# Reordering of the split-precision matmuls that open each mixer layer and the dense feed-forward, with waits on the high halves first

A Trainium2 kernel in raw Bass, reviewed for correctness before it was run.

## The reference

~~~python
import jax, jax.numpy as jnp
from jax import lax
import numpy as np
D_MODEL = 1024
BATCH = 1
SEQ = 256
DEPTH = 2
CTX_LEN = 256
GRID_W = 64
N_HEADS = 8
N_KV_HEADS = 2
HEAD_DIM = 64
ATTN_W = N_HEADS * HEAD_DIM
KV_W = N_KV_HEADS * HEAD_DIM
CONV_W = D_MODEL - ATTN_W
MIX_W = ATTN_W + CONV_W
IN_W = ATTN_W + 2 * KV_W + 2 * CONV_W
CONV_K = 31
D_FF = 2816
N_EXPERTS = 8
TOP_K = 2
Q_BLOCK = 128
ROPE_THETA = 10000.0
EPS = 1e-6
kernel_name = "hybrid_attn_conformer_moe_prefix_dit"
def rmsnorm(x, g):
    xf = x.astype(jnp.float32)
    y = xf * lax.rsqrt(jnp.mean(xf * xf, axis=-1, keepdims=True) + EPS)
    return (y * g.astype(jnp.float32)).astype(x.dtype)
def layernorm(x, g, b):
    xf = x.astype(jnp.float32)
    mu = jnp.mean(xf, axis=-1, keepdims=True)
    var = jnp.mean(jnp.square(xf - mu), axis=-1, keepdims=True)
    y = (xf - mu) * lax.rsqrt(var + EPS)
    return (y * g.astype(jnp.float32) + b.astype(jnp.float32)).astype(x.dtype)
def rope_tables(n_tokens):
    rows = n_tokens // GRID_W
    row = jnp.repeat(jnp.arange(rows), GRID_W).astype(jnp.float32)
    col = jnp.tile(jnp.arange(GRID_W), rows).astype(jnp.float32)
    half = HEAD_DIM // 2
    inv = ROPE_THETA ** (-jnp.arange(0, half, 2, dtype=jnp.float32) / half)
    ang = jnp.concatenate([row[:, None] * inv, col[:, None] * inv], axis=-1)
    return jnp.cos(ang), jnp.sin(ang)
def apply_rope(x, cos, sin):
    xf = x.astype(jnp.float32).reshape(*x.shape[:-1], HEAD_DIM // 2, 2)
    x0, x1 = xf[..., 0], xf[..., 1]
    c = cos[None, :, None, :]
    s = sin[None, :, None, :]
    out = jnp.stack([x0 * c - x1 * s, x0 * s + x1 * c], axis=-1)
    return out.reshape(x.shape).astype(x.dtype)
def gqa(q, k, v):
    B, L = q.shape[:2]
    G = N_HEADS // N_KV_HEADS
    qg = q.reshape(B, L, N_KV_HEADS, G, HEAD_DIM)
    s = jnp.einsum('bqkgd,bskd->bkgqs', qg, k, preferred_element_type=jnp.float32) * (HEAD_DIM ** -0.5)
    p = jax.nn.softmax(s, axis=-1).astype(v.dtype)
    o = jnp.einsum('bkgqs,bskd->bqkgd', p, v)
    return o.reshape(B, L, ATTN_W)
def blocked_gqa(q, k, v):
    B, S = q.shape[:2]
    nb = S // Q_BLOCK
    qb = q.reshape(B, nb, Q_BLOCK, N_HEADS, HEAD_DIM).swapaxes(0, 1)
    o = lax.map(lambda qi: gqa(qi, k, v), qb)
    return o.swapaxes(0, 1).reshape(B, S, ATTN_W)
def conformer_conv(u, w_dw, b_dw, ln_g, ln_b):
    a, g = jnp.split(u, 2, axis=-1)
    y = a * jax.nn.sigmoid(g)
    y = lax.conv_general_dilated(
        y, w_dw[:, None, :].astype(y.dtype), window_strides=(1,),
        padding=[(CONV_K // 2, CONV_K // 2)],
        dimension_numbers=('NWC', 'WIO', 'NWC'), feature_group_count=CONV_W) + b_dw
    return jax.nn.silu(layernorm(y, ln_g, ln_b))
def split_heads(z, n):
    return z.reshape(*z.shape[:2], n, HEAD_DIM)
def mixer(h_lat, h_ctx, cos, sin, w_in, q_g, k_g, w_dw, b_dw, ln_g, ln_b, w_out, ctx_out):
    cuts = [ATTN_W, ATTN_W + KV_W, ATTN_W + 2 * KV_W]
    q, k, v, u = jnp.split(h_lat @ w_in, cuts, axis=-1)
    if ctx_out:
        qc, kc, vc, uc = jnp.split(h_ctx @ w_in, cuts, axis=-1)
    else:
        kc, vc = jnp.split(h_ctx @ w_in[:, ATTN_W:ATTN_W + 2 * KV_W], 2, axis=-1)
    q = apply_rope(rmsnorm(split_heads(q, N_HEADS), q_g), cos, sin)
    k = apply_rope(rmsnorm(split_heads(k, N_KV_HEADS), k_g), cos, sin)
    kc = rmsnorm(split_heads(kc, N_KV_HEADS), k_g)
    vc = split_heads(vc, N_KV_HEADS)
    k_all = jnp.concatenate([k, kc], axis=1)
    v_all = jnp.concatenate([split_heads(v, N_KV_HEADS), vc], axis=1)
    a_lat = blocked_gqa(q, k_all, v_all)
    c_lat = conformer_conv(u, w_dw, b_dw, ln_g, ln_b)
    o_lat = jnp.concatenate([a_lat, c_lat], axis=-1) @ w_out
    if not ctx_out:
        return o_lat, None
    qc = rmsnorm(split_heads(qc, N_HEADS), q_g)
    a_ctx = gqa(qc, kc, vc)
    c_ctx_out = conformer_conv(uc, w_dw, b_dw, ln_g, ln_b)
    o_ctx = jnp.concatenate([a_ctx, c_ctx_out], axis=-1) @ w_out
    return o_lat, o_ctx
def swiglu(h, w1, w3, w2):
    return (jax.nn.silu(h @ w1) * (h @ w3)) @ w2
def moe_swiglu(h, w_r, b_r, w1, w3, w2):
    B, L, D = h.shape
    hf = h.reshape(B * L, D)
    logits = (hf @ w_r).astype(jnp.float32) + b_r.astype(jnp.float32)
    top_v, top_i = lax.top_k(logits, TOP_K)
    gates = jax.nn.softmax(top_v, axis=-1)
    combine = jnp.sum(jax.nn.one_hot(top_i, N_EXPERTS, dtype=jnp.float32) * gates[..., None], axis=-2)
    combine = combine.astype(h.dtype)
    out = jnp.zeros_like(hf)
    for e in range(N_EXPERTS):
        out = out + combine[:, e:e + 1] * swiglu(hf, w1[e], w3[e], w2[e])
    return out.reshape(B, L, D)
def modulation(cvec, w_ada, b_ada):
    return jnp.split(jax.nn.silu(cvec) @ w_ada + b_ada, 6, axis=-1)
def setup_inputs(seed: int = 0) -> dict:
    key = jax.random.key(seed)
    ks = jax.random.split(key, 32)
    f32 = jnp.float32
    n_dense = (DEPTH + 1) // 2
    n_moe = DEPTH // 2
    def nrm(k, shape, scale):
        return jax.random.normal(k, shape, f32) * scale
    return dict(
        x=nrm(ks[0], (BATCH, SEQ, D_MODEL), 1.0),
        c=nrm(ks[1], (BATCH, D_MODEL), 1.0),
        ctx=nrm(ks[2], (BATCH, CTX_LEN, D_MODEL), 1.0),
        c_ctx=nrm(ks[3], (D_MODEL,), 1.0),
        w_ada=nrm(ks[4], (DEPTH, D_MODEL, 6 * D_MODEL), D_MODEL ** -0.5),
        b_ada=nrm(ks[5], (DEPTH, 6 * D_MODEL), 0.01),
        norm1_g=1.0 + nrm(ks[6], (DEPTH, D_MODEL), 0.01),
        w_in=nrm(ks[7], (DEPTH, D_MODEL, IN_W), D_MODEL ** -0.5),
        q_norm_g=1.0 + nrm(ks[8], (DEPTH, HEAD_DIM), 0.01),
        k_norm_g=1.0 + nrm(ks[9], (DEPTH, HEAD_DIM), 0.01),
        dw_w=nrm(ks[10], (DEPTH, CONV_K, CONV_W), CONV_K ** -0.5),
        dw_b=nrm(ks[11], (DEPTH, CONV_W), 0.01),
        conv_ln_g=1.0 + nrm(ks[12], (DEPTH, CONV_W), 0.01),
        conv_ln_b=nrm(ks[13], (DEPTH, CONV_W), 0.01),
        w_out=nrm(ks[14], (DEPTH, MIX_W, D_MODEL), MIX_W ** -0.5),
        norm2_g=1.0 + nrm(ks[15], (DEPTH, D_MODEL), 0.01),
        ffn_w1=nrm(ks[16], (n_dense, D_MODEL, D_FF), D_MODEL ** -0.5),
        ffn_w3=nrm(ks[17], (n_dense, D_MODEL, D_FF), D_MODEL ** -0.5),
        ffn_w2=nrm(ks[18], (n_dense, D_FF, D_MODEL), D_FF ** -0.5),
        router_w=nrm(ks[19], (n_moe, D_MODEL, N_EXPERTS), D_MODEL ** -0.5),
        router_b=nrm(ks[20], (n_moe, N_EXPERTS), 0.01),
        exp_w1=nrm(ks[21], (n_moe, N_EXPERTS, D_MODEL, D_FF), D_MODEL ** -0.5),
        exp_w3=nrm(ks[22], (n_moe, N_EXPERTS, D_MODEL, D_FF), D_MODEL ** -0.5),
        exp_w2=nrm(ks[23], (n_moe, N_EXPERTS, D_FF, D_MODEL), D_FF ** -0.5),
        final_g=1.0 + nrm(ks[24], (D_MODEL,), 0.01),
    )
def reference(x, c, ctx, c_ctx, w_ada, b_ada, norm1_g, w_in, q_norm_g, k_norm_g, dw_w, dw_b,
              conv_ln_g, conv_ln_b, w_out, norm2_g, ffn_w1, ffn_w3, ffn_w2, router_w, router_b,
              exp_w1, exp_w3, exp_w2, final_g):
    cos, sin = rope_tables(x.shape[1])
    xc = ctx
    for l in range(DEPTH):
        last = l == DEPTH - 1
        sh1, sc1, g1, sh2, sc2, g2 = [m[:, None, :] for m in modulation(c, w_ada[l], b_ada[l])]
        csh1, csc1, cg1, csh2, csc2, cg2 = modulation(c_ctx, w_ada[l], b_ada[l])
        h_lat = rmsnorm(x, norm1_g[l]) * (1.0 + sc1) + sh1
        h_ctx = rmsnorm(xc, norm1_g[l]) * (1.0 + csc1) + csh1
        o_lat, o_ctx = mixer(h_lat, h_ctx, cos, sin, w_in[l], q_norm_g[l], k_norm_g[l],
                             dw_w[l], dw_b[l], conv_ln_g[l], conv_ln_b[l], w_out[l], not last)
        x = x + g1 * o_lat
        h_lat = rmsnorm(x, norm2_g[l]) * (1.0 + sc2) + sh2
        if l % 2 == 0:
            i = l // 2
            f_lat = swiglu(h_lat, ffn_w1[i], ffn_w3[i], ffn_w2[i])
        else:
            i = l // 2
            f_lat = moe_swiglu(h_lat, router_w[i], router_b[i], exp_w1[i], exp_w3[i], exp_w2[i])
        if not last:
            xc = xc + cg1 * o_ctx
            h_ctx = rmsnorm(xc, norm2_g[l]) * (1.0 + csc2) + csh2
            if l % 2 == 0:
                f_ctx = swiglu(h_ctx, ffn_w1[i], ffn_w3[i], ffn_w2[i])
            else:
                f_ctx = moe_swiglu(h_ctx, router_w[i], router_b[i], exp_w1[i], exp_w3[i], exp_w2[i])
            xc = xc + cg2 * f_ctx
        x = x + g2 * f_lat
    return rmsnorm(x, final_g)
_drawn_inputs = setup_inputs
def setup_inputs(seed=0):
    import zlib
    import numpy as np
    out = dict(_drawn_inputs(seed))
    spreads = {}
    factors = {'norm1_g': 8.0,
     'q_norm_g': 8.0,
     'k_norm_g': 8.0,
     'dw_b': 8.0,
     'conv_ln_g': 4.259,
     'conv_ln_b': 5.171,
     'router_b': 30.343,
     'final_g': 32.361,
     'norm2_g': 3.202}
    for name, (base, spread) in spreads.items():
        noise = np.random.default_rng([zlib.crc32(name.encode()), seed]).standard_normal(out[name].shape)
        drawn = base * np.exp(spread * noise) if base else spread * noise
        out[name] = __import__('jax').numpy.asarray(drawn.astype(out[name].dtype))
    for name, factor in factors.items():
        out[name] = (out[name] * factor).astype(out[name].dtype)
    return out
~~~

## The kernel before

This version passed the check below.

Parts that the change does not touch are left out, as marked.

~~~python
from contextlib import ExitStack
import concourse.bass as bass
from concourse import mybir
ALU = mybir.AluOpType
ACT = mybir.ActivationFunctionType
F32 = mybir.dt.float32
F32R = mybir.dt.float32r
AX = mybir.AxisListType.X
P = 128
D = 1024
KT = D // P
S = 256
TT = 2 * S
HD = 64
NQ = 512
NC = 4
INW = 1792
TAPS = 31
PAD = TAPS // 2
FF = 2816
NF = FF // P
NE = 8
EPS = 1e-6
C = 128
ROUNDS = -(-S // C)
BIG = 1000.0
SLOTS = 5
SLOT = 2 * 3 * D
OFF = [s * SLOT for s in range(SLOTS)]
TAIL = OFF[4] + SLOT
RING = TAIL + 3 * D
MOE0 = 56
STAGE = SLOTS - 1
LN_MEAN = [[7, 8, 9, 10], [2, 2, 2, 2]]
LN_SUB = [12, 3]
LN_VAR = [15, 7]
TAPS_AT_UNIT = [[7, 8], [8, 9], [9, 9], [8, 9]]
TAPS_AT_HEAD = [10, 11, 8, 11, 7, 0]
TAPS_AT_PAIR = 6
IN_TILES = 14
V_TILE = 8
MOD_TURNS = [(0, 0), (0, 1), (0, 2), (1, 1), (1, 2), (1, 0)]
MOD_PIECES = [(l, b, n) for l, b in MOD_TURNS for n in ([0, 3, 1, 2] if (l, b) == (1, 0) else range(4))]
QK_ORDER = [4, 0, 1, 2, 3]
TILE_ORDER = [list(range(IN_TILES)), [0, 1, 2, 3, 8, 4, 5, 6, 7, 9, 10, 11, 12, 13]]
LAYER = IN_TILES + KT
DIAGONALS = [(0, k) for k in range(TAPS)] + [(1, k) for k in range(TAPS - 10, TAPS)]
UNIT_DONE_AT = [[2, 4, 6, 8], [2, 4, 7, 9]]
UNIT = 2048
RAW = 11
HIS = 5
CH = 6
TILES = [4, 4, 4, 4, 4, 2]
NG = NE * CH
# ... lines 55 to 74 left out
H_UNIT, Y_UNIT, UNITS = unit_numbers()
CONSTS = ["ident", "mean_d", "mean_head", "mean_conv", "rot", "halves", "before", "ones"]
SEL = 8
FIRST = SEL + 2 * P
COS = SEL + len(CONSTS) * P
SIN = COS + S
IOTA = SIN + S
REV = IOTA + ROUNDS * C
NCONST = REV + NE
def backbone(nc, t, out):
    with ExitStack() as ctx:
        def sb(name, cols, rows=P):
            return ctx.enter_context(nc.sbuf_tensor(name, [rows, cols], F32))
        def sem(name):
            return ctx.enter_context(nc.semaphore(name))
# ... lines 90 to 123 left out
        row_at = ctx.enter_context(nc.sbuf_tensor("row_of_choice", [P, 4], mybir.dt.uint32))
        rows_kept = nc.dram_tensor("expert_rows", [(NE - 1) * C, D], F32, kind="Internal").ap()
        most = ctx.enter_context(nc.sbuf_tensor("most_tokens_of_an_expert", [P, 1], mybir.dt.int32))
        bank = [ctx.enter_context(nc.psum_tensor(f"bank{i}", [P, 512], F32)) for i in range(8)]
# ... lines 128 to 187 left out
        mix_hi = [[slot_r[3 - k // 4 * 2][:, 4096 + k % 4 * TT:4096 + (k % 4 + 1) * TT] for k in range(KT)],
                  [scr_r[:, k * TT + S:(k + 1) * TT] for k in range(KT)]]
        x_lo = [hT_r[:, k * TT:(k + 1) * TT] for k in range(KT)]
        cdiag = [scr[:, o + 1792 + i * P:o + 1792 + (i + 1) * P] for i in range(4)] + \
                [acc[i // 2][:, S + i % 2 * P:S + (i % 2 + 1) * P] for i in range(8)]
# ... lines 193 to 202 left out
        L = [{n: sem(f"{n}_{l}") for n in names} | once for l in range(2)]
# ... lines 204 to 207 left out
        f_mm, f_silu, a_ready, y_mm, x2 = sem("f_mm"), sem("f_silu"), sem("a_ready"), sem("y_mm"), sem("x2")
        hi_ready, lo_ready, y_part = sem("hi_ready"), sem("lo_ready"), sem("y_part")
        tok_mm, tok_ready, lg_mm, dm_ready, ed_ready, mask_ready, pos_mm, pos_ready = (
            sem(n) for n in ["tok_mm", "tok_ready", "lg_mm", "dm_ready", "ed_ready", "mask_ready",
# ... lines 212 to 221 left out
        xf, sqf, sumf, rootf, invf, outn, stored = (
            sem(n) for n in ["xf", "sqf", "sumf", "rootf", "invf", "outn", "stored"])
        mx_mm, mx_hi, mx_lo, hx_hi, hx_lo, h_ctx = (sem(n) for n in ["mx_mm", "mx_hi", "mx_lo", "hx_hi", "hx_lo", "h_ctx"])
        first_tap, q_root, q_inv, vT_ready = (
            sem(n) for n in ["first_tap", "q_root", "q_inv", "vT_ready"])
# ... lines 227 to 234 left out
        fills, slot_of = [], []
        def slot(n, k, w, at=0, halves=False):
            s = slot_of[n]
            a = at if halves else OFF[s] + at
            return (slot_r[s] if halves else ring)[:, a:a + k * w].rearrange("p (k n) -> p k n", k=k)
        def fill(parts, free, s):
            n = len(fills)
            slot_of.append(s)
            fills.append(([(slot(n, k, w, at), src) for k, w, at, src in parts], free))
            return n
        F = [{"ada": {}, "u": [], "wo": []}, {"ada": {}, "u": [], "wo": []}]
# ... lines 246 to 248 left out
        def units(l, i, s):
            F[l]["u"].append(fill([(KT, 256, 0, k_major(t["w_in"][l], 768 + 256 * i, 1024 + 256 * i)),
                                   (KT, 256, KT * 256, k_major(t["w_in"][l], 1280 + 256 * i, 1536 + 256 * i))],
                                  (mx_mm, 4 * i + 4) if l == 0 else (mx_mm, 2 * IN_TILES) if i else (L[1]["wo_mm"], 4), s))
        def heads(l, s_qkv):
            F[l]["qkv"] = fill([(KT, 768, 0, k_major(t["w_in"][l], 0, 768))],
                               (mx_mm, IN_TILES * (l + 1)), s_qkv)
        def out_projection(l, i, s):
            F[l]["wo"].append(fill([(KT, 512, 0, k_major(t["w_out"][l], 512 * i, 512 * i + 512))],
# ... lines 258 to 291 left out
        out_projection(1, 1, 1)
        assert len(fills) == MOE0
        level = [0] * SLOTS
        landed = []
        freed = []
        last = {}
        for n, (parts, free) in enumerate(fills):
            sl = slot_of[n]
            level[sl] += 16 * len(parts)
            landed.append(level[sl])
            if n == F[1]["wo"][1]:
                freed.append((mx_mm, IN_TILES + 5))
            elif sl == STAGE and sl in last and last[sl] < F[0]["w2"][0] < n:
                freed.append((f_mm, 2 * NF))
# ... lines 306 to 310 left out
        stage = slot_r[STAGE]
        h_hi = [stage[:, k * TT:(k + 1) * TT] for k in range(KT)]
        h_lo = [hT_r[:, k * TT:(k + 1) * TT] for k in range(KT)]
        piece_hi = [stage[:, 4096 + i * D:4096 + (i + 1) * D].rearrange("p (k n) -> p k n", k=KT) for i in range(2)]
        f2_hi = [slot_r[0][:, 4096 + i * D:4096 + (i + 1) * D] for i in range(2)]
        def piece_head(h):
            return f2_hi[h % 2].rearrange("p (k n) -> p k n", k=KT) if h in (2, 3) else piece_hi[h % 2]
        a_hi = [slot_r[1][:, 4096 + i * TT:4096 + (i + 1) * TT] for i in range(2)]
        a_lo = [scr_r[:, i * TT:(i + 1) * TT] for i in range(16)] + \
               [tail_r[:, i * TT:(i + 1) * TT] for i in range(6)]
        def piece(h, halves=False):
            n, half = divmod(h, 2)
            return slot(F[0]["w13"][n // 2], KT, 256, half * KT * 256, halves)[:, :, (n % 2) * P:(n % 2 + 1) * P]
        def f2_row(n, halves=False):
            return slot(F[0]["w2"][n // 2], 2, D, 0, halves)[:, n % 2, :]
        def piece_count(h):
            return h + 1 if h < 4 else KT + h + 1
        def h_count(k):
            return 5 + k
        def second_count(n, a):
            return KT + 2 * NF + 2 * n + 1 + a
        def mixer_tile(g, halves=False):
            l, i = divmod(g, LAYER)
            if i >= IN_TILES:
                j = i - IN_TILES
# ... lines 336 to 342 left out
            return slot(F[l]["qkv"], KT, 768, 0, halves)[:, :, at:at + P]
        def mixer_hi(g):
            l, i = divmod(g, LAYER)
            if l == 0:
                if i < IN_TILES:
# ... lines 348 to 380 left out
        TAP_STEPS = [4 * (TAPS - 1), 3 * (TAPS - 1) - 10]
        DIAG_AT_TILE = 5
        DIAG_AT_HEAD = [4, 4, 4, 4, 3, 1, 1]
# ... lines 384 to 400 left out
        MISC_MM, MISC_BEFORE = misc_steps()
# ... lines 402 to 416 left out
        def rounds(eng, body, end):
# ... lines 418 to 421 left out
            with eng.If(n > C):
                end(0, False)
                body(1)
                end(1, True)
            with eng.Else():
                end(0, True)
        block = ctx.enter_context(nc.Block())
        @block.sync
# ... lines 430 to 482 left out
        def _(pe):
# ... lines 484 to 516 left out
            def turn_first(n):
                pe.wait_ge(mod_row, n + 1)
                for j in range(4):
                    at = 32 * (4 * n + j)
                    i = mm(bank[7][:, at:at + 2], mrow0[n][:, j * P:(j + 1) * P], con[:, 0:2], start=True, stop=True)
                if n == 3:
                    i.then_inc(mod_t, 1)
# ... lines 524 to 536 left out
                pe.wait_ge(mod_row, turn + 4)
                pe.wait_ge(mod_done, turn)
                for n in range(4):
                    i = pe.transpose(bank[7][:, n * P:(n + 1) * P], mrow[turn % 2][:, n * P:(n + 1) * P], ident)
                i.then_inc(mod_t, 1)
            def norm_stat(sq, src, k, T):
                pe.wait_ge(sq, k + 1)
                for b in range(T // P):
                    i = mm(bank[4][32 * b:32 * b + 32, 0:P], const("mean_d")[:, 0:32], src[:, k, b * P:(b + 1) * P],
                           start=(k == 0), stop=(k == KT - 1))
                if k == KT - 1:
                    i.then_inc(norm_mm, 1)
            def norm_broadcast(number, T, ps=bank[5]):
                pe.wait_ge(norm_inv, number)
                for b in range(T // P):
                    i = mm(ps[:, b * P:(b + 1) * P], ident[0:T // 4, 32 * b:32 * b + 1].to_broadcast([T // 4, P]),
                           rstd[0:T // 4, 0:P], start=True, stop=True)
                i.then_inc(norm_spread, 1)
            for l in range(2):
                m = L[l]
                ns = len(segs[l])
                TQ = ns * S
                if l == 0:
                    for k in range(KT):
                        norm_stat(m["sq1"], hv, k, TT)
                    pe.wait_ge(silu_ready, 2)
                    pe.wait_ge(xt_even, 4)
                    pe.wait_ge(xt_odd, 4)
                    first_modulation(0)
                    norm_broadcast(1, TT)
                    first_modulation(1)
                    vectors_turned()
                    turn_first(0)
                    first_modulation(2)
                    turn_first(1)
                    first_modulation(3)
                    turn_first(2)
                    turn_first(3)
                else:
                    norm_broadcast(4, TT)
                def split_product(ps, i_, k, x, T):
                    hi, lo = mixer_hi(LAYER * l + i_)[:, k, :], mixer_tile(LAYER * l + i_, True)[:, k, :]
                    mm(ps, hi, x[l][k][:, 0:T], start=(k == 0), stop=False)
                    mm(ps, hi, x_lo[k][:, 0:T], start=False, stop=False)
                    return mm(ps, lo, x[l][k][:, 0:T], start=False, stop=(k == KT - 1))
                def split_tile(i_, ps, T):
                    pe.wait_ge(mx_lo, LAYER * l + i_ + 1)
                    for k in range(KT):
                        i = split_product(ps[:, 0:T], i_, k, x_hi, T)
                    i.then_inc(mx_mm, 1)
                def values_turned():
                    pe.wait_ge(vT_ready, l + 1)
                    for n in range(4):
                        i = pe.transpose(bank[4][:, n * P:(n + 1) * P], kswap[:, n * P:(n + 1) * P], ident)
                    i.then_inc(m["v_mm"], 1)
                def conv_taps(a, b):
                    for n in range(a, b):
                        c, k = DIAGONALS[n]
                        pe.wait_ge(m["glu"], c + 1)
                        pe.wait_ge(m["cd_ready"], n + 1)
                        mm(bank[7 - c][:, 0:S], cdiag[n % 12], ypad[:, c, 0, k:k + S],
                           start=(n in (0, TAPS)), stop=(k == TAPS - 1)).then_inc(m["cd_mm"], 1)
                if l == 0:
                    pe.wait_ge(mx_lo, 2)
                    for k in range(KT):
                        pe.wait_ge(hx_lo, k + 1)
                        for w in range(2):
                            i = split_product(bank[2 * w][:, :], w, k, x_hi, TT)
                            if k == KT - 1:
                                i.then_inc(mx_mm, 1)
                    modulate(0, 1, 0)
                    for w in range(2, V_TILE):
                        c, half = divmod(w, 2)
                        if c >= 2:
                            pe.wait_ge(m["glu"], c - 1)
                        split_tile(w, bank[2 * half + c % 2], TT)
                        modulate(0, 1 + (w - 1) // 4, (w - 1) % 4)
                        if w == 6:
                            turn_modulation(0, 1)
                else:
                    pe.wait_ge(mx_lo, LAYER + 4)
                    for k in range(KT):
                        pe.wait_ge(hx_lo, 2 * KT + k + 1)
                        for w in range(4):
                            i = split_product(bank[2 * (w % 2) + w // 2][:, 0:S], w, k, x_hi, S)
                            if k == KT - 1:
                                i.then_inc(mx_mm, 1)
                    split_tile(4, bank[4], TT)
                    for w in range(4, V_TILE):
                        c, half = divmod(w, 2)
                        pe.wait_ge(m["glu"], c - 1)
                        split_tile(w + 1, bank[2 * half + c % 2], S)
                        if w == 4:
                            values_turned()
                        conv_taps(DIAG_AT_TILE * (w - 4), DIAG_AT_TILE * (w - 3))
                if l == 0:
                    pe.wait_ge(rest_in, 16)
                def rotate(at, ps):
                    if at:
                        pe.wait_ge(m["qk_raw"], at + 1)
                    else:
                        pe.wait_ge(m["qk_norm"], l + 1)
                    mm(ps[:, 0:S], const("rot"), qn[QK_ORDER[at]][:, 0:S],
                       start=True, stop=True).then_inc(m["qk_rot"], 1)
                for i_ in range(7):
                    if l == 0 and i_ == 0:
                        split_tile(V_TILE, bank[4], TT)
                    if i_ < 5:
                        j = QK_ORDER[i_]
                        T = TQ if j < 4 else TT
                        if i_ >= 2:
                            pe.wait_ge(m["qk_sq"], i_ - 1)
                            pe.wait_ge(m["qk_raw"], i_ - 1)
                        else:
                            pe.wait_ge(m["glu"], 3 + i_)
                        split_tile(V_TILE + 1 + i_, bank[i_ % 2], T)
                    if l == 0 and i_ == 0:
                        values_turned()
                    at = i_ - 1
                    if 0 <= at < 5:
                        pe.wait_ge(m["qk_sq"], at + 1)
                        if at == 0:
                            i = mm(bank[2][:, :], const("mean_head"), tmpA[0][:, :], start=True, stop=True)
                        else:
                            if at >= 2:
                                pe.wait_ge(q_root, 4 * l + at - 1)
                            for b in range(TQ // P):
                                q0 = 8 * QK_ORDER[at] + 2 * b
                                i = mm(bank[3][:, q0:q0 + 2], tmpA[at % 2][:, b * P:(b + 1) * P],
                                       const("mean_head")[:, 0:P:HD], start=True, stop=True)
                        i.then_inc(m["qk_stat"], 1)
                    if l == 0 and i_ == 5:
# ... lines 669 to 676 left out
                    if i_ == 4:
                        pe.wait_ge(m["root"], 2)
                        pe.wait_ge(m["roped"], 1)
                        mm(bank[2][:, :], const("halves"), qn[4], start=True, stop=True).then_inc(m["ks_mm"], 1)
                    if l == 0 and i_ == 0:
                        modulate(0, 2, 3)
# ... lines 683 to 700 left out
                U = pairs(l)
# ... lines 702 to 704 left out
                def score(p):
# ... lines 706 to 712 left out
                    for hh in range(2):
                        key = qn[4] if c // 2 == hh else kswap
                        i = mm(bank[2 * (p % 2) + hh][:, 0:TT - k0 * P], qn[c][HD * hh:HD * hh + HD, q0:q0 + P],
                               key[HD * hh:HD * hh + HD, k0 * P:TT], start=True, stop=True)
                    i.then_inc(m["sc_mm"], 1)
                score(0)
                for st in range(len(U) + 2):
                    if st + 1 < len(U):
                        score(st + 1)
                    if st == 0:
# ... lines 723 to 727 left out
                    p = st - 1
                    if 0 <= p < len(U):
                        nk = 4 - U[p][2]
                        for hh in range(2):
# ... lines 732 to 756 left out
                    p = st - 2
                    if 0 <= p < len(U):
                        c, qt, k0, sg = U[p]
                        kv = c // 2
                        nk = 4 - k0
                        pe.wait_ge(m["pt_ready"], 2 * p + 2)
                        if p % 2 == 0 and p:
                            pe.wait_ge(m["o_ready"], p // 2)
                        for kt in range(nk):
                            for hh in range(2):
                                i = mm(bank[6][HD * hh:HD * hh + HD, qt * P:(qt + 1) * P],
                                       vtok[:, k0 + kt, kv * HD:(kv + 1) * HD],
                                       probT[2 * (p % 2) + hh][:, kt * P:(kt + 1) * P],
                                       start=(kt == 0), stop=(kt == nk - 1))
                        i.then_inc(m["pv_mm"], 1)
                pe.wait_ge(m["exp_done"], 2 * len(U))
                pe.wait_ge(m["pt_ready"], 2 * len(U))
                pe.wait_ge(m["o_ready"], len(U) // 2)
                if l == 0:
                    modulate(1, 0, 0)
                def split_pair(j, ks):
                    for k in ks:
                        if j == 0:
                            pe.wait_ge(hx_lo, 2 * KT * l + KT + k + 1)
                        for d in range(2):
                            i = split_product(bank[j + d][:, 0:TQ], IN_TILES + j + d, k, mix_hi, TQ)
                            if k == KT - 1:
                                i.then_inc(m["wo_mm"], 1)
                norm_broadcast(3 * l + 2, TQ, bank[7])
                for j in (0, 2):
                    pe.wait_ge(mx_lo, LAYER * l + IN_TILES + j + 2)
                    split_pair(j, range(NC))
                for j in (0, 2):
                    split_pair(j, range(NC, KT))
                for j in range(4, KT):
                    pe.wait_ge(m["x1"], ns * (j - 3))
                    pe.wait_ge(mx_lo, LAYER * l + IN_TILES + j + 1)
                    for k in range(KT):
                        i = split_product(bank[j % 4][:, 0:TQ], IN_TILES + j, k, mix_hi, TQ)
                    i.then_inc(m["wo_mm"], 1)
                for k in range(KT):
                    norm_stat(m["sq2"], sq2, k, TQ)
                if l == 0:
                    modulate(1, 0, 3)
                norm_broadcast(3 * l + 3, TQ)
                if l == 0:
                    modulate(1, 0, 1)
                    modulate(1, 0, 2)
                if l == 0:
                    pe.wait_ge(lo_ready, piece_count(1))
                    for k in range(KT):
                        pe.wait_ge(lo_ready, h_count(k))
                        for half in range(2):
                            b = bank[2 * half][:, :]
                            hi, lo = piece_hi[half][:, k, :], piece(half, True)[:, k, :]
                            mm(b, hi, h_hi[k], start=(k == 0), stop=False)
                            mm(b, hi, h_lo[k], start=False, stop=False)
                            i = mm(b, lo, h_hi[k], start=False, stop=(k == KT - 1))
                            if k == KT - 1:
                                i.then_inc(f_mm, 1)
                    for n in range(1, NF):
                        if n == 3:
                            turn_modulation(1, 0)
                        if n >= 2:
                            pe.wait_ge(a_ready, n - 1)
                        for half in range(2):
                            h = 2 * n + half
                            b = bank[2 * half + n % 2][:, :]
                            pe.wait_ge(lo_ready, piece_count(h))
                            for k in range(KT):
                                hi, lo = piece_head(h)[:, k, :], piece(h, True)[:, k, :]
                                mm(b, hi, h_hi[k], start=(k == 0), stop=False)
                                mm(b, hi, h_lo[k], start=False, stop=False)
                                i = mm(b, lo, h_hi[k], start=False, stop=(k == KT - 1))
                            i.then_inc(f_mm, 1)
                    def second_row(n, d):
                        b = bank[(d + 4) % 8][:, :]
                        hi = f2_hi[n % 2][:, d * P:(d + 1) * P]
                        lo = f2_row(n, True)[:, d * P:(d + 1) * P]
                        mm(b, hi, a_hi[n % 2], start=(n == 0), stop=False)
                        mm(b, hi, a_lo[n], start=False, stop=False)
                        return mm(b, lo, a_hi[n % 2], start=False, stop=(n == NF - 1))
                    for n in range(NF - 2):
                        pe.wait_ge(lo_ready, second_count(n, 1))
                        for d in range(KT):
                            if n == 0 and d == 4:
                                pe.wait_ge(a_ready, NF)
                            i = second_row(n, d)
                        i.then_inc(y_part, 1)
                    pe.wait_ge(lo_ready, second_count(NF - 2, 1))
                    for d in range(4):
                        second_row(NF - 2, d)
                    pe.wait_ge(lo_ready, second_count(NF - 1, 1))
                    for d in range(KT):
                        second_row(NF - 1, d).then_inc(y_mm, 1)
                        if d < 4:
                            second_row(NF - 2, d + 4)
                    for d in range(KT):
                        norm_stat(L[1]["sq1"], hv, d, TT)
            pe.wait_ge(vec_in, 16 * 2)
            for k in range(KT):
                if k < 6:
                    pe.wait_ge(L[1]["h2_ready"], k + 1)
# ... lines 860 to 876 left out
            mask = [small[:, 0:NE], small[:, NE:2 * NE]]
            mm(bank[5][:, 0:NE], const("before"), mask[0], start=True, stop=True)
            mm(bank[5][:, NE:2 * NE], const("before"), mask[1], start=True, stop=False)
            mm(bank[5][:, NE:2 * NE], const("ones"), mask[0], start=False, stop=True).then_inc(pos_mm, 1)
            mm(bank[4][:, 0:NE], const("ones"), mask[0], start=True, stop=False)
            mm(bank[4][:, 0:NE], const("ones"), mask[1], start=False, stop=True).then_inc(pos_mm, 1)
            def bank_free(key):
                by_act, by_dve = MISC_BEFORE[key]
# ... lines 885 to 913 left out
            def scatter(r, pr):
# ... lines 915 to 918 left out
                to = selT[:, n * P:(n + 1) * P]
                mm(ps, to, y_hi[:, half * 512:(half + 1) * 512], start=True, stop=False)
                mm(ps, to, y_lo[:, half * 512:(half + 1) * 512], start=False, stop=True).then_inc(misc_mm, 1)
            def residual_rows(pr):
                half, n = divmod(pr, 2)
# ... lines 924 to 928 left out
            def gate_rows(half):
                bank_free(("gate", half))
                for c in range(4):
                    i = mm(bank[7][:, c * P:(c + 1) * P],
                           mods[1][:, 40 + 4 * half + c, 0:1].to_broadcast([P, P]), ident, start=True, stop=True)
                i.then_inc(misc_mm, 1)
            def experts(r):
# ... lines 936 to 940 left out
                def unit_first(g, m, part):
                    e, j = divmod(g, CH)
                    v = UNITS * r + H_UNIT[g, m, part]
                    kk = KT // halves(j)
                    hi = hi_unit(v).rearrange("p (k n) -> p k n", k=kk)
                    lo = lo_unit(v).rearrange("p (k n) -> p k n", k=kk)
                    ps = bank[2 * (g % 2) + m][0:C, 0:TILES[j] * P]
                    pe.wait_ge(unit_lo, v + 1)
                    for q in range(kk):
                        k = part * kk + q
                        mm(ps, xg_hi[place(e)][:, k, :], hi[:, q, :], start=(k == 0), stop=False)
                        mm(ps, xg_lo[place(e)][:, k, :], hi[:, q, :], start=False, stop=False)
                        i = mm(ps, xg_hi[place(e)][:, k, :], lo[:, q, :], start=False, stop=(k == KT - 1))
                    i.then_inc(unit_done, 1)
                def second(g):
# ... lines 956 to 959 left out
                    for part in range(halves(j)):
# ... lines 961 to 968 left out
                        v = UNITS * r + Y_UNIT[g, part]
                        hi = hi_unit(v).rearrange("p (q n) -> p q n", q=2)
                        lo = lo_unit(v).rearrange("p (q n) -> p q n", q=2)
                        pe.wait_ge(unit_lo, v + 1)
                        for i_ in range(2):
                            q = 2 * part + i_
                            a, z = j == 0 and q == 0, j == CH - 1 and q == 1
                            for d in range(2):
                                ps = bank[4 + d][0:C, :]
                                cols = slice(d * 512, (d + 1) * 512)
                                mm(ps, aT_hi[:, q, :], hi[:, i_, cols], start=a, stop=False)
                                mm(ps, aT_lo[:, q, :], hi[:, i_, cols], start=False, stop=False)
                                i = mm(ps, aT_hi[:, q, :], lo[:, i_, cols], start=False, stop=z)
                        i.then_inc(unit_done, 1)
                def rows_at(e, pr):
# ... lines 984 to 1028 left out
        def _(act):
# ... lines 1030 to 1072 left out
            def mixer_halves(l, i):
                if l == 0 and i < IN_TILES:
                    if i >= 3:
                        act.wait_ge(mx_mm, i - 2)
                elif l == 0:
                    act.wait_ge(mx_mm, IN_TILES)
                    act.wait_ge(mod_t, 5)
                    if i >= IN_TILES + 4:
                        act.wait_ge(L[0]["wo_mm"], i - IN_TILES - 3)
                elif i < IN_TILES:
                    if i >= 5:
                        act.wait_ge(mx_mm, IN_TILES + (i - 4 if i < 9 else i - 3))
                else:
                    act.wait_ge(mx_mm, IN_TILES + 4 if i < IN_TILES + 4 else 2 * IN_TILES)
                w = TILE_ORDER[l][i] if i < IN_TILES else i
                if w in (0, 4):
# ... lines 1089 to 1091 left out
                if w in (IN_TILES, IN_TILES + 4):
                    arrived(act, F[l]["wo"][(w - IN_TILES) // 4])
                f(mixer_hi(LAYER * l + i), mixer_tile(LAYER * l + i), ACT.Copy).then_inc(mx_hi, 1)
            def shift_halves():
                for c in range(KT):
# ... lines 1097 to 1101 left out
                    act.wait_ge(h_ctx, c + 1)
                    f(x_hi[0][c], hv[:, c, :], ACT.Copy).then_inc(hx_hi, 1)
                    if c == 0:
                        mixer_halves(0, 0)
                        mixer_halves(0, 1)
            def next_shift_halves():
                for c in range(KT):
# ... lines 1109 to 1114 left out
                    if c == 0:
                        act.wait_ge(h_ctx, KT + KT // 2 + 1)
                    f(x_hi[1][c], hv[:, c, :], ACT.Copy).then_inc(hx_hi, 1)
            def shift(m, l, which, done, ready):
                for c in range(6 if l else KT):
# ... lines 1120 to 1125 left out
                    if l == 0:
                        act.wait_ge(m[ready], c + 1)
                        act.wait_ge(h_ctx, KT + c // 2 + 1)
                        f(h_hi[c], hv[:, c, :], ACT.Copy).then_inc(hi_ready, 1)
            def piece_halves(h):
                if h >= 4:
                    act.wait_ge(f_mm, h - 1)
                if h % 4 == 0:
                    arrived(act, F[0]["w13"][h // 4])
                f(piece_head(h), piece(h), ACT.Copy).then_inc(hi_ready, 1)
            def second_halves(n):
                if n >= 2:
                    act.wait_ge(y_part, n - 1)
                if n % 2 == 0:
                    arrived(act, F[0]["w2"][n // 2])
                f(f2_hi[n % 2], f2_row(n), ACT.Copy).then_inc(hi_ready, 1)
                act.wait_ge(a_ready, n + 1)
                f(a_hi[n % 2], aT[n], ACT.Copy).then_inc(hi_ready, 1)
            def split_hi(v, end=UNITS):
                if v < end:
# ... lines 1146 to 1149 left out
            for l in range(2):
                m = L[l]
                ns = len(segs[l])
                TQ = ns * S
                if l == 0:
# ... lines 1155 to 1189 left out
                for c in range(NC):
                    act.wait_ge(mx_mm, IN_TILES * l + UNIT_DONE_AT[l][c])
                    if c >= 2:
                        act.wait_ge(m["glu"], c - 1)
# ... lines 1194 to 1200 left out
                    elif c == 1:
# ... lines 1202 to 1207 left out
                        conv_diagonals(5, 8)
                        act.wait_ge(mx_mm, IN_TILES + 5)
                        f(kswap, bank[4][:, :], ACT.Copy).then_inc(vT_ready, 1)
                        conv_diagonals(8, 12)
# ... lines 1212 to 1224 left out
                if l == 0:
                    act.wait_ge(mx_mm, V_TILE + 1)
                    f(kswap, bank[4][:, :], ACT.Copy).then_inc(vT_ready, 1)
                for st in range(6):
                    if st < 5:
                        j = QK_ORDER[st]
                        T = TQ if j < 4 else TT
                        act.wait_ge(mx_mm, IN_TILES * l + V_TILE + 2 + st)
                        if st >= 2:
                            act.wait_ge(m["qk_stat"], st - 1)
# ... lines 1235 to 1267 left out
                U = pairs(l)
                act.wait_ge(m["roped"], 4)
                for st in range(len(U) + 3):
                    p = st - 3
                    if 0 <= p < len(U) and p % 2 == 1:
# ... lines 1273 to 1275 left out
                        if l or sg:
                            act.wait_ge(m["o_ready"], p // 2 + 1)
                            f(mix_hi[l][c], hv[:, c, 0:TQ], ACT.Copy).then_inc(hx_hi, 1)
                    if st < len(U):
                        n = TT - U[st][2] * P
# ... lines 1281 to 1304 left out
                for c in range(NC):
# ... lines 1306 to 1309 left out
                    act.wait_ge(m["mix_ready"], NC * l + c + 1)
                    f(mix_hi[l][NC + c], hv[:, NC + c, 0:TQ], ACT.Copy).then_inc(hx_hi, 1)
                if l == 1:
                    for j in range(4, KT):
# ... lines 1314 to 1445 left out
        def _(dve):
# ... lines 1447 to 1474 left out
            def mixer_rest(l, i):
                g = LAYER * l + i
                dve.wait_ge(mx_hi, g + 1)
                tt(mixer_tile(g, True), mixer_tile(g), mixer_hi(g).bitcast(F32), ALU.subtract).then_inc(mx_lo, 1)
            def x_rest(l, k):
                dve.wait_ge(hx_hi, 2 * KT * l + k + 1)
                T = S if l and k >= KT else TT
                hi = (x_hi if k < KT else mix_hi)[l][k % KT]
                tt(x_lo[k % KT][:, 0:T], hv[:, k % KT, 0:T], hi.bitcast(F32), ALU.subtract).then_inc(hx_lo, 1)
            def piece_rest(h):
                dve.wait_ge(hi_ready, piece_count(h))
                tt(piece(h, True), piece(h), piece_head(h).bitcast(F32), ALU.subtract).then_inc(lo_ready, 1)
            def second_rest(n):
                dve.wait_ge(hi_ready, second_count(n, 0))
                tt(f2_row(n, True), f2_row(n), f2_hi[n % 2].bitcast(F32), ALU.subtract).then_inc(lo_ready, 1)
                dve.wait_ge(hi_ready, second_count(n, 1))
                tt(a_lo[n], aT[n], a_hi[n % 2].bitcast(F32), ALU.subtract).then_inc(lo_ready, 1)
            def modulation(l, b):
# ... lines 1493 to 1507 left out
            for l in range(2):
                m = L[l]
                ns = len(segs[l])
                TQ = ns * S
# ... lines 1512 to 1629 left out
                else:
                    dve.wait_ge(m["cd_mm"], len(DIAGONALS))
                    ts(acc[0][:, 0:TQ], bank[7][:, 0:TQ], vec2[:, 32 + 4 * l:33 + 4 * l], None,
                       ALU.add).then_inc(m["conv3"], 1)
                    dve.wait_ge(m["conv_step"], 76)
                    tt(acc[1][:, 0:TQ], acc[1][:, 0:TQ], bank[6][:, 0:TQ], ALU.add).then_inc(m["conv3"], 1)
                U = pairs(l)
# ... lines 1637 to 1702 left out
                for c in range(KT + 2):
# ... lines 1704 to 1714 left out
                    if l == 0 and c >= 2:
                        dve.wait_ge(hi_ready, h_count(c - 2))
                        tt(h_lo[c - 2], hv[:, c - 2, :], h_hi[c - 2].bitcast(F32), ALU.subtract).then_inc(lo_ready, 1)
                if l == 0:
                    for n in range(NF):
# ... lines 1720 to 1971 left out
_INS = ["x", "c", "ctx", "c_ctx", "w_ada", "b_ada", "norm1_g", "w_in", "q_norm_g", "k_norm_g", "dw_w", "dw_b",
        "conv_ln_g", "conv_ln_b", "w_out", "norm2_g", "ffn_w1", "ffn_w3", "ffn_w2", "router_w", "router_b",
        "exp_w1", "exp_w3", "exp_w2", "final_g"]
def kernel(**inputs):
# ... lines 1976 to 1982 left out
    for name, a in host.items():
        arrays[f"in_{name}"] = a
        t[name] = nc.dram_tensor(f"in_{name}", a.shape, F32, kind="ExternalInput").ap()
    out = nc.dram_tensor("out", [1, S, D], F32, kind="ExternalOutput").ap()
# ... lines 1987 to 1990 left out
~~~

## The change

Each float32r product is built from three terms: weight-high by x-high, weight-low by x-high, and weight-high by x-low. The change lets TensorE start the first term of each k row once ScalarE has written the high halves, without waiting for VectorE's residue of that row's activations. A new helper, `split_row`, issues the terms row by row across the open banks and waits for the low weights and then the low activations only where they are read. The first two piece halves of the feed-forward get the same treatment, with `hi_ready` waited on before `lo_ready`.

~~~diff
--- before.py
+++ after.py
@@ -578,8 +578,19 @@
                     hi, lo = mixer_hi(LAYER * l + i_)[:, k, :], mixer_tile(LAYER * l + i_, True)[:, k, :]
                     mm(ps, hi, x[l][k][:, 0:T], start=(k == 0), stop=False)
                     mm(ps, hi, x_lo[k][:, 0:T], start=False, stop=False)
                     return mm(ps, lo, x[l][k][:, 0:T], start=False, stop=(k == KT - 1))
+                def split_row(ps, tiles, k, T):
+                    for w in tiles:
+                        mm(ps[w], mixer_hi(LAYER * l + w)[:, k, :], x_hi[l][k][:, 0:T], start=(k == 0), stop=False)
+                    pe.wait_ge(mx_lo, LAYER * l + len(tiles))
+                    for w in tiles:
+                        mm(ps[w], mixer_tile(LAYER * l + w, True)[:, k, :], x_hi[l][k][:, 0:T], start=False, stop=False)
+                    pe.wait_ge(hx_lo, 2 * KT * l + k + 1)
+                    for w in tiles:
+                        i = mm(ps[w], mixer_hi(LAYER * l + w)[:, k, :], x_lo[k][:, 0:T], start=False, stop=(k == KT - 1))
+                        if k == KT - 1:
+                            i.then_inc(mx_mm, 1)
                 def split_tile(i_, ps, T):
                     pe.wait_ge(mx_lo, LAYER * l + i_ + 1)
                     for k in range(KT):
                         i = split_product(ps[:, 0:T], i_, k, x_hi, T)
@@ -596,15 +607,12 @@
                         pe.wait_ge(m["cd_ready"], n + 1)
                         mm(bank[7 - c][:, 0:S], cdiag[n % 12], ypad[:, c, 0, k:k + S],
                            start=(n in (0, TAPS)), stop=(k == TAPS - 1)).then_inc(m["cd_mm"], 1)
                 if l == 0:
-                    pe.wait_ge(mx_lo, 2)
+                    pe.wait_ge(mx_hi, 2)
                     for k in range(KT):
-                        pe.wait_ge(hx_lo, k + 1)
-                        for w in range(2):
-                            i = split_product(bank[2 * w][:, :], w, k, x_hi, TT)
-                            if k == KT - 1:
-                                i.then_inc(mx_mm, 1)
+                        pe.wait_ge(hx_hi, k + 1)
+                        split_row([bank[0][:, :], bank[2][:, :]], range(2), k, TT)
                     modulate(0, 1, 0)
                     for w in range(2, V_TILE):
                         c, half = divmod(w, 2)
                         if c >= 2:
@@ -613,15 +621,12 @@
                         modulate(0, 1 + (w - 1) // 4, (w - 1) % 4)
                         if w == 6:
                             turn_modulation(0, 1)
                 else:
-                    pe.wait_ge(mx_lo, LAYER + 4)
+                    pe.wait_ge(mx_hi, LAYER + 4)
                     for k in range(KT):
-                        pe.wait_ge(hx_lo, 2 * KT + k + 1)
-                        for w in range(4):
-                            i = split_product(bank[2 * (w % 2) + w // 2][:, 0:S], w, k, x_hi, S)
-                            if k == KT - 1:
-                                i.then_inc(mx_mm, 1)
+                        pe.wait_ge(hx_hi, 2 * KT + k + 1)
+                        split_row([bank[2 * (w % 2) + w // 2][:, 0:S] for w in range(4)], range(4), k, S)
                     split_tile(4, bank[4], TT)
                     for w in range(4, V_TILE):
                         c, half = divmod(w, 2)
                         pe.wait_ge(m["glu"], c - 1)
@@ -804,15 +809,16 @@
                     modulate(1, 0, 2)
                 if l == 0:
                     pe.wait_ge(lo_ready, piece_count(1))
                     for k in range(KT):
+                        pe.wait_ge(hi_ready, h_count(k))
+                        for half in range(2):
+                            b = bank[2 * half][:, :]
+                            mm(b, piece_hi[half][:, k, :], h_hi[k], start=(k == 0), stop=False)
+                            mm(b, piece(half, True)[:, k, :], h_hi[k], start=False, stop=False)
                         pe.wait_ge(lo_ready, h_count(k))
                         for half in range(2):
-                            b = bank[2 * half][:, :]
-                            hi, lo = piece_hi[half][:, k, :], piece(half, True)[:, k, :]
-                            mm(b, hi, h_hi[k], start=(k == 0), stop=False)
-                            mm(b, hi, h_lo[k], start=False, stop=False)
-                            i = mm(b, lo, h_hi[k], start=False, stop=(k == KT - 1))
+                            i = mm(bank[2 * half][:, :], piece_hi[half][:, k, :], h_lo[k], start=False, stop=(k == KT - 1))
                             if k == KT - 1:
                                 i.then_inc(f_mm, 1)
                     for n in range(1, NF):
                         if n == 3:
~~~

## The check

The check is the build for the chip, then a run in the instruction-level simulator with its race detector on. The run must end, and the outputs must be finite and agree with the reference within bounds. The ways it can end:

A. it passes
B. a data race: two accesses to the same memory (SBUF, PSUM or DRAM) that nothing orders, a PSUM bank conflict among them
C. a semaphore race: a wait that different increments can meet, or an increment or clear that is not ordered with a wait and can change what the wait sees
D. deadlock or hang: instructions wait on each other for ever, whether the build finds the cycle, the simulator stops, or the run times out
E. NaN or inf turns up in an output or on the way
F. wrong values: finite, but they differ from the reference by more than the check allows
G. a read of memory that was never written or still holds another tile's data, or an access out of bounds
H. the build refuses the kernel: no space, an operand or instruction that the hardware rules do not allow, or a check of the builder such as low-precision accumulation
I. the chip stops the program with an error

## The review, before the run

**High operands read earlier (RAW).** This is the main new exposure.
- In layer 0, `pe.wait_ge(mx_hi, 2)` covers tiles 0 and 1. ScalarE writes both in `shift_halves` right after `x_hi[0][0]`.
- `pe.wait_ge(hx_hi, k + 1)` covers `x_hi[0][k]`, because each copy ends in `.then_inc(hx_hi, 1)` in order of c.
- In layer 1, the base of `2 * KT` is right. Layer 0 adds 8 increments for x, 4 for the attention halves and 4 for the convolution halves, so 16. `x_rest` already waits on `2 * KT * l + k + 1` before reading the same buffer.
- `LAYER + 4` on `mx_hi` matches `mixer_rest`, which waits for `g + 1`.

**Feed-forward counts.** `h_count(k)` is 5 + k: four pieces, then k + 1 activation copies. VectorE uses the same threshold, `dve.wait_ge(hi_ready, h_count(c - 2))`, before reading `h_hi`. PE may therefore read `h_hi[k]` at that count. `lo_ready >= piece_count(1)` = 2 still stands before the loop, and it covers `piece_hi[0..1]` and their low parts.

**Low operands.**
- The weight-low term follows `pe.wait_ge(mx_lo, LAYER * l + len(tiles))`, which is 2 or 26 (LAYER is 22). These are the old thresholds.
- The x-low term follows `hx_lo, 2 * KT * l + k + 1`, or `lo_ready, h_count(k)`.
- The low weights overwrite the raw tile in place, but PE does not touch that range until the `mx_lo` wait.

**PSUM banks entered earlier (WAR).** This place deserves the least trust, since the omitted code holds some of the readers.
- Layer 0, banks 0 and 2: PE has already waited for `xt_even` 4, `xt_odd` 4 and `mod_row` 1 to 4. `hx_hi` also follows `h_ctx`, so earlier VectorE work is ordered through ScalarE.
- Layer 1, banks 0 to 3: these held feed-forward outputs d = 4 to 7. The `norm_stat` calls wait for all eight `L[1]["sq1"]` squares, which follow the residual updates that read those banks.
- Feed-forward, banks 0 and 2: these held output projections j = 4 and 6. All eight `sq2` waits come after the `x1` updates.

**Accumulation groups.** The simultaneous groups sit in different banks: 0, 2 in layer 0; 0, 2, 1, 3 in layer 1; 0, 2 in the feed-forward. No start clears another group's written bits, which the Trainium skill's PSUM page says happens per bank and quadrant. Each bank gets start on its first matmul at k = 0 and stop on its last, the x-low term at k = 7. There are 24 matmuls per bank, as before.

**Increments.** `split_row` increments `mx_mm` once per tile at k = 7, so 2 in layer 0 and 4 in layer 1. `f_mm` still rises by 2. Tile w's increment sits on its own last matmul. When `mx_mm` reaches 1, every read of tile 0 is finished, so ScalarE may reuse its high buffer (`i >= 3` waits for `i - 2`). `UNIT_DONE_AT` = 2 still means banks 0 and 2 are complete. In layer 1 PE then continues in banks 1 and 3, and then in bank 4.

**Deadlock.** Every new wait is implied by an old one: `mx_lo` follows `mx_hi`, `hx_lo` follows `hx_hi`, and low `lo_ready` follows `hi_ready`. All old waits are still met before the same increments, so no new cycle exists.

**Semaphore races.** In the code shown, `mx_hi`, `hx_hi` and `hi_ready` are raised only by ScalarE, in program order. VectorE already waits on them at the same counts.

**Shapes and dtypes.** Operands, widths (TT or S) and float32r views match the old calls. `ps[w]` is indexed with the same bank formula.

**Numerics.** The same three products are summed in fp32; only the order of the last two changes. A rounding-size shift is unlikely to flip a router choice.

Chances: A 0.92, B 0.03, C 0.01, D 0.01, E 0.003, F 0.012, G 0.008, H 0.005, I 0.002.
Forecast: A.

## The result

The version passed the check. It also gave the right result on a Trainium2 chip.

## Which parts matter

Each of these was run through the same check:

- the change without its part at lines 600 to 606 (from `pe.wait_ge(mx_lo, 2)`) of the kernel before: passed the check
- the change without its part at lines 808 to 814 (from `pe.wait_ge(lo_ready, h_count(k))`) of the kernel before: passed the check

## Why

The change issues the same matmuls in another order, adds waits on the high halves, and moves some waits on the low halves later in PE's stream. It holds because every operand still has its own wait before its first read, and every increment still sits on the last matmul of its bank.

**High halves.** `pe.wait_ge(mx_hi, 2)` and `pe.wait_ge(hx_hi, k + 1)` stand before layer 0's first terms. Layer 1 uses `LAYER + 4` = 26 and `2 * KT + k + 1` = 17 + k. The base of 16 matches `x_rest`, which waits for `2 * KT * l + k + 1` before it reads the same halves. Had layer 1 waited for `k + 1`, counts left over from layer 0 would have met it and PE could have read `x_hi[1][k]` too early (not run).

**Low halves.** In `split_row`, the weight-low term follows `pe.wait_ge(mx_lo, LAYER * l + len(tiles))`, which is 2 and then 26. The x-low term follows `pe.wait_ge(hx_lo, 2 * KT * l + k + 1)`. A threshold one lower on `mx_lo` could leave the last tile's residue unordered with its read (not run). `tiles` is a `range`, so it has a length and can be walked three times.

**Feed-forward.** The weight-low term now comes before `pe.wait_ge(lo_ready, h_count(k))`. It is covered by `pe.wait_ge(lo_ready, piece_count(1))` before the loop, which is 2, one for each of the two pieces. `h_hi[k]` is covered by `hi_ready` at 5 + k, the count VectorE uses before it reads the same buffer.

**Banks entered earlier.** The feed-forward's second product puts output d in bank `(d + 4) % 8`, so d = 4 to 7 lie in banks 0 to 3. Before layer 1 writes there, PE has passed all eight `sq1` waits and `norm_broadcast(4, TT)`. The instructions that read those banks are among the omitted lines. That they finish before those waits is inferred, and the race detector's clean run agrees with it.

**Accumulation.** Rows interleave across banks, and each open group has a bank to itself: 0 and 2, or 0, 2, 1 and 3. Per the Trainium skill's PSUM page, a first matmul clears written bits over a whole bank in its quadrants. Two of these groups in one bank would therefore have lost partial sums (not run). `start` is only on the first term at k = 0, and `stop` only on the x-low term at k = 7.

**Release counts.** At k = 7 the last loop increments `mx_mm` per tile in the order of w. In layer 1 the first two increments finish banks 0 and 2 and bring the count to 16. ScalarE's first unit waits for that count, `IN_TILES * l + UNIT_DONE_AT[l][c]`, while PE goes on in banks 1 and 3 and then in bank 4; it returns to bank 0 after `pe.wait_ge(m["glu"], c - 1)`. Incrementing after the weight-low term would have released a bank still due its last matmul (not run).

**Runs.** The whole change passed, and so did the change without its layer 0 part and, in a separate run, the change without its feed-forward part. Neither of these two parts is needed for the other to pass. The layer 1 part was present in every run of the change. Leaving it out is not run, and it needs no partner to be explained. The passes also show that exchanging the last two terms of the sum stayed within the bounds.

The evidence does not say how wide the margins are, or whether TensorE starts sooner: no times are shown.

## On a chip

The version also gave the right result on a Trainium2 chip, so the simulator's answer was borne out there. The Trainium skill's PSUM page says that two engines on one bank and quadrant at once raise an error, and that a mistake between accumulation groups gives wrong numbers with no error. That the result was right on the chip speaks against both here, but it does not measure how close in time the accesses come.

## The review in hindsight

The forecast was right. The deciding step was to give each operand its own threshold in numbers: 2 and 26 for the weights, 16 + k + 1 for layer 1's activations, 5 + k for the feed-forward. The high-half thresholds of layer 1 and the feed-forward were then compared with waits that VectorE already used on the same buffers, and the low-weight ones with the old waits. Following the per-tile `mx_mm` increments to `UNIT_DONE_AT` closed the other dangerous place, early release of a bank.

The bank argument was the weakest. For layer 0, "`hx_hi` also follows `h_ctx`, so earlier VectorE work is ordered through ScalarE" rests on code not shown, and the earlier readers of banks 0 and 2 are not named. The review did mark that area as the one deserving the least trust. For layer 1 it cited only the `sq1` waits; `norm_broadcast(4, TT)`, which waits for `norm_inv`, stands later in PE's own stream and adds to that argument.

## What to carry to other kernels

When a wait on a final value is replaced by an earlier wait on a partial one, list every operand and destination of the moved instructions and find a threshold for each, with the base carried over from earlier trips. The old wait may have protected a bank as well as an input. When accumulation groups are interleaved, check that no two that each begin with `start` share a bank and quadrant, that start and stop are on the first and last matmul actually issued, and that the increment is on that last one or on a later matmul.
